# A change to a kernel

A Trainium2 kernel in raw Bass. Each change is traced through the code before it is run; then its result is given, and at the end why.

## The inputs

From the reference program:

~~~python
D_MODEL = 1024
BATCH = 1
SEQ = 512
DEPTH = 2
N_MIXERS = 2
N_A_LAYERS = (DEPTH + 1) // 2
N_B_LAYERS = DEPTH // 2
GDN_HEADS = 8
GDN_DK = 128
GDN_DV = 128
GDN_CONV = 4
GDN_CHUNK = 64
GDN_HK = GDN_HEADS * GDN_DK
GDN_HV = GDN_HEADS * GDN_DV
GDN_IN = 2 * GDN_HK + 2 * GDN_HV + 2 * GDN_HEADS
GDN_CONV_CH = 2 * GDN_HK + GDN_HV
DSW_GROUPS = ((128, 1), (512, 4), (2048, 16))
DSW_N_GROUPS = len(DSW_GROUPS)
DSW_HEADS = 8
DSW_DH = 64
DSW_HG = DSW_HEADS * DSW_DH
DSW_IN = 3 * DSW_N_GROUPS * DSW_HG
REL_BUCKETS = 32
REL_MAX_DIST = 2048
REL_HEADS = DSW_N_GROUPS * DSW_HEADS
FFN_HIDDEN = -(-8 * D_MODEL // (3 * 256)) * 256
RMS_EPS = 1e-6
HEAD_DIM = 64
ROPE_THETA = 10000.0
NORM_EPS = 1e-6
NEG = -1e30
BRANCH_W = D_MODEL // 2
N_BRANCH = 4
NSA_HEADS = BRANCH_W // HEAD_DIM
NSA_KV = 2
NSA_R = NSA_HEADS // NSA_KV
CMP_LEN = 32
CMP_STRIDE = 16
CMP_HIDDEN = 256
SEL_LEN = 64
SEL_TOPK = 16
NSA_WINDOW = 512
SEL_Q_CHUNK = 32
FORCE_BONUS = 1e3
SWA_KV = 2
Q_BLOCK = 128
def setup_inputs(seed=0):
    out = dict(first_inputs(seed))
    for name, value in second_inputs(seed + 1).items():
        if name != "x":
            out[name + "_2"] = value
    return out
def setup_inputs(seed=0):
    import zlib
    import numpy as np
    out = dict(_drawn_inputs(seed))
    spreads = {}
    factors = {'norm_mix': 2.973,
     'gdn_out_norm': 4.472,
     'dsw_q_norm': 27.738,
     'dsw_k_norm': 21.986,
     'swa_sinks_2': 200.0,
     'conv_b_2': 200.0,
     'conv_ln_b_2': 200.0,
     'ffn_conv_b_2': 69.671,
     'norm_ffn': 6.61,
     'rel_bias': 3.225,
     'norm_mix_pre_2': 4.893,
     'norm_mix_post_2': 28.946,
     'norm_ffn_pre_2': 13.969,
     'norm_ffn_post_2': 28.574,
     'nsa_cmp_pos_2': 60.165,
     'conv_ln_g_2': 64.0,
     'pool_scale_2': 11.294,
     'nsa_cmp_w1_2': 2.726}
    for name, (base, spread) in spreads.items():
        noise = np.random.default_rng([zlib.crc32(name.encode()), seed]).standard_normal(out[name].shape)
        drawn = base * np.exp(spread * noise) if base else spread * noise
        out[name] = jnp.asarray(drawn.astype(out[name].dtype))
    for name, factor in factors.items():
        out[name] = (out[name] * factor).astype(out[name].dtype)
    return out
~~~

## The kernel

This version passes the check below. Parts that the changes do not touch are left out, as marked.

~~~python
import math
from contextlib import ExitStack, contextmanager
import numpy as np
import concourse.bass as bass
from concourse import mybir
from concourse.alu_op_type import AluOpType as ALU
F32 = mybir.dt.float32
ACT = mybir.ActivationFunctionType
AX = mybir.AxisListType
ds = bass.ds
P = 128
S = 512
D = 1024
KT = D // P
TT = S // P
# ... lines 16 to 23 left out
WG, WH, WD = 3, 8, 64
WHG = WH * WD
DILATIONS = (1, 4, 16)
# ... lines 27 to 30 left out
BW = 512
# ... lines 32 to 38 left out
def bucket_of(dist):
    exact = BUCKETS // 2
    d = np.maximum(dist, 1).astype(np.float32)
    scaled = np.log(d / np.float32(exact)) / np.float32(math.log(2048 / exact))
    large = exact + (scaled * np.float32(BUCKETS - exact)).astype(np.int32)
    return np.where(dist < exact, dist, np.minimum(large, BUCKETS - 1))
def constant_tables():
    p = np.arange(P)
    row, col = p[:, None], p[None, :]
# ... lines 48 to 56 left out
    t["chunkmask"] = ((row // GC == col // GC) & (row <= col)) * 1.0
    t["resets"] = np.broadcast_to((np.arange(S) % GC != 0) * 1.0, (GH, S))
    t["hot8"] = np.eye(GH)
    hot = []
    for dil, off in ((1, 0), (4, 0), (16, 0), (1, P)):
        limit = 31 if dil == 16 else P
        dist = 127 - np.arange(256) + off
        valid = (dist >= 0) & (dist <= limit) & (np.arange(256) < 255)
        b = np.where(valid, bucket_of(np.maximum(dist, 0) * dil), BUCKETS)
        hot.append((np.arange(BUCKETS + 1)[:, None] == b[None, :]) * 1.0)
# ... lines 67 to 74 stand in the diff
    t["sin"] = np.sin(ang) * np.where(p % 64 < 32, -1.0, 1.0)[:, None]
    t["swap"] = ((row // 64 == col // 64) & ((row - col) % 64 == 32)) * 1.0
    t["band"] = np.concatenate([np.where(col > row, 0.0, NEG), np.where(col <= row, 0.0, NEG)], 1)
    end = np.arange(NCMP) * CMP_STRIDE + CMP_LEN - 1
    seen = [end[None, :] <= (i * P + row) for i in range(TT)]
    t["cmpadd"] = np.concatenate([np.where(m, 0.0, NEG) for m in seen], 1)
    t["cmpmul"] = np.concatenate(seen, 1) * 1.0
    t["poolinv"] = np.broadcast_to(
        np.concatenate([1.0 / np.minimum(np.arange(16) + 1, w) for w in POOLW]), (P, 64))
    return {k: np.ascontiguousarray(v, dtype=np.float32) for k, v in t.items()}
# ... lines 85 to 94 left out
class Links:
    def __init__(self, engine, sem, base=0):
        self.engine, self.sem, self.base, self.n = engine, sem, base, 0
    def do(self, instruction):
        self.n += 1
        instruction.then_inc(self.sem, 1)
        self.engine.wait_ge(self.sem, self.base + self.n)
class Core:
    def __init__(self, nc, ctx, ins, out):
        self.nc, self.ins, self.out = nc, ins, out
# ... lines 105 to 109 left out
        sb = lambda name, shape: ctx.enter_context(nc.sbuf_tensor(name, shape, F32))
# ... lines 111 to 113 left out
        self.slots = [sb(f"weight_slot{i}", [P, SLOT]) for i in range(2)]
# ... lines 115 to 119 left out
        self.ident = sb("ident", [P, P])
# ... lines 121 to 126 left out
        self.ps = ctx.enter_context(nc.psum_tensor("psum", [P, 8, 512], F32))
        self.places = {}
    def next_sems(self):
        return list(self.banks[1 - self.turn])
    def const(self, name, rows=P):
        w = TABLES[name].shape[1]
        return self.ins["constants"][0:rows, PLACES[name]:PLACES[name] + w]
    def column(self, name, n=0):
        return self.places[name] + n
    @contextmanager
    def stage(self, **buffers):
        self.turn ^= 1
        bank, used = self.banks[self.turn], self.banks[1 - self.turn]
        numbers = [s.num for s in used]
        assert numbers == list(range(numbers[0], numbers[0] + BANK))
        with ExitStack() as ctx:
            made = [ctx.enter_context(self.nc.sbuf_tensor(f"{k}_{self.nc.next_id()}", list(v), F32))
                    for k, v in buffers.items()]
            block = ctx.enter_context(self.nc.Block(no_gpsimd_drain=True))
            @block.gpsimd
# ... lines 147 to 157 stand in the diff
    if not first:
        pe.sem_inc(done, 2)
    with pe.Fori(0, steps // 2) as i:
        for s in range(2):
            pe.wait_ge(loaded[s], i * (16 * dmas) + (landed + 16 * dmas))
            pe.wait_ge(freed, i * 2 + (first + s + 1))
            for t in range(tiles):
# ... lines 165 to 170 left out
def columns(w, n0, n):
    return w.rearrange("(k p) n -> p k n", p=P)[:, :, ds(n0, n)]
def set_up(c, ring, w_ab, resets, scalars):
    nc, ins = c.nc, c.ins
    rows = []
    def vectors(name, ap, half=None):
        rows.append((name, ap, half))
    def flat(name):
# ... lines 179 to 191 left out
    loads, at = [], 0
    for name, ap, _ in rows:
# ... lines 194 to 196 left out
        for part, c0, w in parts:
# ... lines 198 to 209 left out
    with c.stage(x_rows=[P, TT, D]) as (block, sems, x_rows):
        (cond_loaded, vecs_loaded, cleared, turned, copied, cond_ready, squared, rooted) = sems[:8]
# ... lines 212 to 216 left out
        def _(pool):
            nc.gpsimd.memset(vec_rows[:, 7, :], 0.0).then_inc(cleared, 1)
            nc.gpsimd.memset(c.eps[:, :], EPS).then_inc(cleared, 1)
        @block.sync
        def _(sp):
            sp.dma_start(cond_rows[:, :], ins["c"].rearrange("a (k p) -> (a k) p", p=P)).then_inc(cond_loaded, 16)
            sp.dma_start(c.ident[:, :], c.const("ident")).then_inc(cond_loaded, 16)
            for t in range(TT):
                sp.dma_start(x_rows[:, t, :], ins["x"][0, t * P:(t + 1) * P, :]).then_inc(x_loaded[t], 16)
            ada.load(sp, ring, 0)
            sp.wait_ge(cleared, 1)
            for tile, r, k, c0, w, src in late:
                sp.dma_start(vec_rows[r:r + k, tile, c0:c0 + w], src).then_inc(c.vecs_late, 16)
            sp.wait_ge(c.ada_loaded[ADA_FIRST - 1], 16)
            for n in range(len(ring), ADA_FIRST + len(ring)):
                sp.wait_ge(ada.multiplied, n - len(ring) + 1)
                ada.load(sp, ring, n)
# ... lines 234 to 305 left out
    def __init__(self, c, sems, rows=5, columns=7):
        self.c, self.rows, self.columns = c, rows, columns
        self.spaced, self.multiplied, self.kept, self.turned, self.biased = sems
# ... lines 309 to 349 left out
    def __init__(self, c, sems, diagonal, gain, shift=None, bank=0):
        self.c, self.diagonal, self.gain, self.shift, self.bank = c, diagonal, gain, shift, bank
        self.diagonal_ready, self.spread, self.scaled, self.ready = sems
# ... lines 353 to 375 left out
class RowStats:
    def __init__(self, c, sems, square, total, inverse, bank=1):
        self.c, self.square, self.total, self.inverse, self.bank = c, square, total, inverse, bank
        self.squared, self.summed, self.turned, self.rooted = sems
    def spread(self, pe, diagonal_ready):
# ... lines 381 to 389 left out
    def root(self, act):
# ... lines 391 to 394 left out
    def tensor(self, pe):
# ... lines 396 to 400 left out
        last.then_inc(self.turned, 1)
    def begin(self, dve):
        dve.sem_inc(self.summed, 1)
        self.c.nc.vector.memset(self.total[:, :], 0.0).then_inc(self.summed, 1)
    def add_tile(self, dve, n, s):
        dve.wait_ge(self.squared, n + 1)
        dve.wait_ge(self.summed, n + 2)
        self.c.nc.vector.tensor_tensor(self.total[:, :], self.total[:, :], self.square[:, s, :], ALU.add).then_inc(self.summed, 1)
    def invert(self, dve):
        dve.wait_ge(self.rooted, 1)
        self.c.nc.vector.tensor_copy(self.c.energy[:, :], self.c.ps[:, self.bank, 0:TT])
        return self.c.nc.vector.reciprocal(self.inverse[:, :], self.c.small[:, 0, :])
def modulated(c, layer, half):
    gain, shift = (layer * 2 + half) * KT, modulation(c, layer, 3 * half)
    return lambda k: c.gains[:, gain + k:gain + k + 1], lambda k: c.mod[:, shift + k:shift + k + 1]
class ProjectOut:
    def __init__(self, c, load, kt, moving, loaded, done, freed, **before):
# ... lines 418 to 427 stand in the diff
    def vector(self, dve, finish, stats):
        stats.begin(dve)
        with dve.Fori(0, KT // 2) as i:
            for s in range(2):
                dve.wait_ge(self.done, i * 2 + (self.first + s + 3))
                finish(i * 2 + s, self.c.ps[:, 4 * s, :]).then_inc(self.freed, 1)
                stats.add_tile(dve, i * 2 + s, s)
        stats.invert(dve)
    def scalar(self, act, stats):
        for n in range(KT):
            act.wait_ge(self.freed, self.first + n + 3)
            stats.square_tile(act, n, n % 2, self.c.x[:, n, :])
        stats.root(act)
def project_out(c, w, kt, moving, finish):
    with c.stage(square=[P, 2, S], total=[P, S]) as (block, sems, square, total):
        out = ProjectOut(c, lambda n: columns(w, n * P, P), kt, moving, sems[0:2], sems[2], sems[3])
# ... lines 444 to 450 stand in the diff
            stats.tensor(pe)
        @block.scalar
        def _(act):
            out.scalar(act, stats)
        @block.vector
        def _(dve):
            dve.sem_inc(out.freed, 2)
            out.vector(dve, finish, stats)
# ... lines 459 to 462 left out
class SevenProducts:
# ... lines 464 to 473 left out
        self.loaded = sems[0:2]
        self.before = 0
        self.folded, self.half_done, self.done, self.combined, self.t_in, self.t_hidden, self.multiplied, self.link = sems[2:10]
    def block(self, slot, b, kc=4):
        return slot[:, b * 512:b * 512 + kc * P]
    def operand(self, hidden, name, k):
        at = {"b11": 0, "b21": 0, "b22": 1, "t3": 1}
        if name in at:
            far = name in ("b21", "b22")
            of = self.hidden if hidden else self.c.h
# ... lines 484 to 488 left out
    def sync(self, sp, load_in, load_out, ahead=False):
# ... lines 490 to 533 left out
        def products(s, bank, hidden, k0, kc, begin, end, folds, first=False):
# ... lines 535 to 615 left out
def swiglu(c, layer, ahead=None):
    nc = c.nc
    w_in, w_out = c.ins["w_ffn_in"][layer, :, :], c.ins["w_ffn_out"][layer, :, :]
    with c.nc.sbuf_tensor(f"ffn_hidden{layer}", [P, FT, S], F32) as hidden:
        with c.stage(gate=[P, 2, S], up=[P, 2, S], diagonal=[P, S], square=[P, 2, S], sums_in=[P, 3, KT // 2, S // 2],
                     sums_hidden=[P, 3, FT // 2, S // 2], work=[P, 3, S // 2]) as (
                block, sems, gate, up, diagonal, square, sums_in, sums_hidden, work):
            gated, added, inverted, diagonal_ready = sems[10:12] + sems[20:22]
# ... lines 624 to 627 left out
            def _(sp):
                ffn.sync(sp, lambda n0, g: columns(w_in, n0 + g * F1, P), lambda n0, k0, kc: columns(w_out, n0, P)[:, k0:k0 + kc, :])
                if ahead is not None:
                    sp.dma_start(ahead, columns(c.ins["w_ada"][1, :, :], 0, 512)).then_inc(c.ada_loaded[0], 16)
                if layer == DEPTH - 1:
                    first_attend_weights(c, sp, 0, ffn.done)
            @block.gpsimd
            def _(pool):
                ffn.gpsimd(pool)
            @block.tensor
            def _(pe):
                norm.tensor(pe)
                ffn.tensor(pe, norm.ready)
                stats.tensor(pe)
                if layer == DEPTH - 1:
                    stats.spread(pe, diagonal_ready)
            @block.scalar
            def _(act):
                norm.scalar(act)
                with act.Fori(0, FT // 2) as i:
                    for s in range(2):
                        act.wait_ge(ffn.combined, i * 8 + (4 * s + 12))
                        nc.scalar.activation(gate[:, s, :], gate[:, s, :], ACT.Silu).then_inc(gated, 1)
                for m in range(ffn.PAIRS):
                    for t in range(2):
                        act.wait_ge(added, 2 * m + t + 1)
                        stats.square_tile(act, 2 * m + t, t, c.x[:, m + t * ffn.PAIRS, :])
                stats.root(act)
            @block.vector
            def _(dve):
# ... lines 658 to 678 left out
                inverse = stats.invert(dve)
# ... lines 680 to 682 left out
def write_out(c):
    nc = c.nc
    with c.stage(x_rows=[P, TT, D]) as (block, sems, x_rows):
        turned, copied, stored = sems[:3]
        @block.tensor
        def _(pe):
            for b in range(8):
                t, half = b // 2, b % 2
                for j in range(4):
                    last = nc.tensor.transpose(c.ps[:, b, j * P:(j + 1) * P],
                                               c.x[:, half * 4 + j, t * P:(t + 1) * P], c.ident[:, :])
                last.then_inc(turned, 1)
        @block.vector
        def _(dve):
            for b in range(8):
                dve.wait_ge(turned, b + 1)
                nc.vector.tensor_copy(x_rows[:, b // 2, (b % 2) * 512:(b % 2 + 1) * 512], c.ps[:, b, :]).then_inc(copied, 1)
        @block.sync
        def _(sp):
            for t in range(TT):
                sp.wait_ge(copied, 2 * t + 2)
                sp.dma_start(c.out[0, t * P:(t + 1) * P, :], x_rows[:, t, :]).then_inc(stored, 16)
            sp.wait_ge(stored, 16 * TT)
# ... lines 706 to 708 left out
    with c.stage(stacked=[P, S], work=[GH, 4, S], root=[P, S]) as (block, sems, stacked, work, root):
# ... lines 710 to 721 left out
        def _(sp):
            for n in range(ADA_FIRST + N, ADA_TILES):
                sp.wait_ge(ada.multiplied, n - N - ADA_FIRST + 1)
                ada.load(sp, ring, n)
            head_weights(c, sp, 0, 0, c.first_head)
        @block.gpsimd
        def _(pool):
            nc.gpsimd.memset(stacked[:, :], 0.0).then_inc(cleared, 1)
# ... lines 730 to 810 left out
def gdn_heads(c, st, decay_rows, decay_cols):
    nc, w = c.nc, c.ins["gdn_w_in"][0, :, :]
    G, E, B = range(3)
    with c.stage(two_qkv=[P, 2, 3, S], root=[P, 2, S], picks=[GH, 2, P], hot=[GH, GH], chunkmask=[P, P]) as (
            block, sems, two_qkv, root, picks, hot, chunkmask):
        square = root
# ... lines 817 to 821 left out
        loaded = (load0, load1)
# ... lines 823 to 825 left out
        def _(sp):
            sp.dma_start(hot[:, :], c.const("hot8", GH)).then_inc(consts, 16)
            sp.dma_start(chunkmask[:, :], c.const("chunkmask")).then_inc(consts, 16)
            head_weights(c, sp, 1, 1, loaded[1])
            with sp.Fori(1, GH // 2) as i:
                for s in range(2):
                    n = i * 2 + s
                    sp.wait_ge(projected, n * TILES + TILES)
                    head_weights(c, sp, n, s, loaded[s])
# ... lines 835 to 987 left out
def gdn_core(c, layer, st, tt, uu):
# ... lines 989 to 991 left out
    with c.stage(levels=[P, LEVELS, P], masked=[P, 2, S], pairs=[P, 2, S], inner=[P, 2, S], normed=[P, 2, S],
# ... lines 993 to 996 left out
        consts, t_begun = sems[28:30]
# ... lines 998 to 1002 left out
        square = pairs
# ... lines 1004 to 1007 left out
        def _(sp):
            sp.dma_start(levels[:, :, :], c.const("levels").rearrange("p (l n) -> p l n", l=LEVELS)).then_inc(consts, 16)
            sp.wait_ge(x_done, 2 + (LAST + 1) * GH)
            out.sync(sp)
# ... lines 1012 to 1033 left out
        def _(pe):
# ... lines 1035 to 1068 left out
            def keys(h):
                pe.wait_ge(u_ready, LAST * GH + (h + 1))
                if h >= 2:
                    pe.wait_ge(w_copied, h - 1)
                for t in range(1, TT):
                    at = slice(t * P, (t + 1) * P)
                    last = nc.tensor.matmul(c.ps[:, 6 + h % 2, at], st["kbg"][:, h, at], uu[:, h, at], start=True, stop=True)
                last.then_inc(w_done, 1)
# ... lines 1077 to 1098 left out
            def values(n, f):
# ... lines 1100 to 1104 left out
                for j in range(HALF):
                    h = f * HALF + j
                    to = c.ps[:, f, j * P:(j + 1) * P]
# ... lines 1108 to 1111 left out
            def outputs(n, f):
# ... lines 1113 to 1116 left out
                for j in range(HALF):
                    h = f * HALF + j
                    to = c.ps[:, 2 + f, j * P:(j + 1) * P]
# ... lines 1120 to 1217 left out
        def _(dve):
# ... lines 1219 to 1267 left out
            def gate(n, f):
                hs, at = slice(f * HALF, (f + 1) * HALF), slice(n * P, (n + 1) * P)
                gain = c.column("gdn_out_norm")
# ... lines 1271 to 1283 left out
def gated_deltanet(c, layer):
    nc = c.nc
    with ExitStack() as ctx:
        sb = lambda name, shape: ctx.enter_context(nc.sbuf_tensor(name, shape, F32))
# ... lines 1288 to 1292 left out
        with nc.sbuf_tensor("decay_rows", [GH, 3, S], F32) as rows, nc.sbuf_tensor("decay_cols", [P, TT, 4 * GH], F32) as cols:
            with (nc.sbuf_tensor("w_decay", [P, KT, 2 * GH], F32) as w_ab, nc.sbuf_tensor("resets", [GH, S], F32) as resets,
                  nc.sbuf_tensor("decay_scalars", [GH, 4], F32) as scalars):
# ... lines 1296 to 1299 left out
def window_biases(c, layer, scratch, biases, ring):
    nc = c.nc
    planes = ((0, 0), (1, 1), (2, 2), (3, 0))
    with c.stage(table=[BUCKETS + 1, WG * WH], hot=[BUCKETS + 1, 4, 256], rows=[WH, 4, 256],
                 classmask=[P, P], flip=[P, P], root=[P, S]) as (block, sems, table, hot, rows, classmask, flip, root):
        loaded, cleared, done, copied, stored, spread, flipped, turned = sems[:8]
# ... lines 1306 to 1313 left out
        def _(pool):
            nc.gpsimd.memset(table[BUCKETS:BUCKETS + 1, :], NEG).then_inc(cleared, 1)
        @block.sync
        def _(sp):
            sp.dma_start(table[0:BUCKETS, :], c.ins["rel_bias"]).then_inc(loaded, 16)
            sp.dma_start(hot[:, :, :], c.const("buckets", BUCKETS + 1).rearrange("b (g n) -> b g n", g=4)).then_inc(loaded, 16)
            sp.dma_start(classmask[:, :], c.const("classmask")).then_inc(loaded, 16)
            sp.dma_start(flip[:, :], c.const("flip")).then_inc(loaded, 16)
            sp.wait_ge(copied, 4)
            sp.dma_start(scratch.rearrange("g h n -> h g n"), rows[:, :, :]).then_inc(stored, 16)
            sp.wait_ge(stored, 16)
            for tile, plane in enumerate((3, 0, 1, 2)):
                src = bass.AP(tensor=scratch.tensor, offset=plane * WH * 256, ap=[[1, P], [256, WH], [1, P]])
                sp.dma_start(falling[:, :, tile, :], src).then_inc(spread, 16)
            first_window_weights(c, sp)
# ... lines 1329 to 1352 left out
        def _(act):
            act.wait_ge(loaded, 64)
            for i in range(1, ADA_FIRST):
                act.dma_start(ring[i], columns(c.ins["w_ada"][1, :, :], i * 512, 512)).then_inc(c.ada_loaded[i], 16)
            norm.scalar(act)
        @block.vector
        def _(dve):
# ... lines 1360 to 1371 left out
            last.then_inc(turned, 1)
            dve.wait_ge(turned, 1)
# ... lines 1374 to 1376 left out
def by_class(ap, dilation):
    return ap.rearrange("p (r i) -> p i r", r=dilation)
def by_token(ap, dilation):
    return ap.rearrange("p (i r) -> p i r", r=dilation)
def window_weights(c, engine, m, loaded):
    g, n, w = m // (WH // 2), m % (WH // 2), c.ins["dsw_w_in"][0, :, :]
    for part in (1, 0, 2):
        engine.dma_start(c.slots[(m + 1) % 2][:, part * D:(part + 1) * D].rearrange("p (k n) -> p k n", k=KT),
                         columns(w, n * P + (part * WG + g) * WHG, P)).then_inc(loaded, 16)
def first_window_weights(c, sp):
    window_weights(c, sp, 0, c.first_weights)
def window_attention(c, biases, o_groups, neg_max, sums, tile):
    nc = c.nc
# ... lines 1390 to 1402 stand in the diff
        Q, K, V, SUMS, SCORES, TURNED, OUT = 0, 1, 2, 3, 4, 6, 7
        column = lambda of, r: of[:, :].rearrange("p (g n a b) -> p g n a b", g=WG, n=NP, a=2)[:, r // 16, r // TT % NP, :, r % TT]
        def keys(r):
            b = r % TT
            two = r // (TT * NP) == 0 and b > 0
            return b, b - two, 1 + two
        @block.gpsimd
        def _(pool):
            for g in range(1, WG):
                for k in range(KT):
                    nc.gpsimd.tensor_copy(by_class(h_of[g][:, k, :], DILATIONS[g]), by_token(c.h[:, k, :], DILATIONS[g])
                                          ).then_inc(permuted, 1)
        @block.sync
        def _(sp):
            def load_half(j, half):
                if j:
                    sp.wait_ge(taken, 2 * (j - 1) + half + 1)
                w = columns(c.ins["w_ada"][1, :, :], (ADA_FIRST + j) * 512, 512)
                sp.dma_start(tile[:, half, :, :], w[:, half * (KT // 2):(half + 1) * (KT // 2), :]).then_inc(half_loaded[half], 16)
            window_weights(c, sp, 1, w_loaded[1])
            load_half(0, 0)
            load_half(0, 1)
            for m in range(2, NM):
                sp.wait_ge(v_projected, m - 1)
                if 3 <= m < ADA_REST + 2:
                    load_half(m - 2, 0)
                window_weights(c, sp, m, w_loaded[m % 2])
                if 3 <= m < ADA_REST + 2:
                    load_half(m - 2, 1)
        @block.tensor
        def _(pe):
            def weights(m, part, k):
# ... lines 1435 to 1486 left out
            def scores(r):
                m = r // TT
                b, first, nk = keys(r)
# ... lines 1490 to 1492 left out
                if r:
                    pe.wait_ge(exped, 2 * r)
# ... lines 1495 to 1499 left out
                last.then_inc(scored, 1)
            def attend(r):
                m = r // TT
                b, first, nk = keys(r)
                pe.wait_ge(turned_copied, r + 1)
                if b == 0:
                    pe.wait_ge(v_ready, m + 1)
                    if m:
                        pe.wait_ge(o_copied, m)
                for j in range(nk):
                    for a in range(2):
                        last = nc.tensor.matmul(c.ps[64 * a:64 * a + 64, OUT, b * P:(b + 1) * P],
                                                v_rows[:, m % 2, first + j, 64 * a:64 * a + 64], probs_t[:, r % 2, a * nk + j, :],
                                                start=(j == 0), stop=(j == nk - 1))
# ... lines 1514 to 1520 stand in the diff
                    a = j // nk
                    last = nc.tensor.transpose(c.ps[:, TURNED, j * P:(j + 1) * P],
                                               probs[:, r % 2, a, (j % nk) * P:(j % nk + 1) * P], c.ident[:, :])
                last.then_inc(turned, 1)
            project_keys(0, range(KT))
            project_queries(0)
# ... lines 1527 to 1560 left out
        def _(act):
# ... lines 1562 to 1582 left out
            def exponents(r):
                nk = keys(r)[2]
# ... lines 1585 to 1590 left out
            def copy_turned(r):
                nk = keys(r)[2]
# ... lines 1593 to 1616 left out
        def _(dve):
# ... lines 1618 to 1620 left out
            def invert(m):
# ... lines 1622 to 1624 left out
                if m:
                    dve.wait_ge(spread, m)
# ... lines 1627 to 1630 left out
            def normalise(m):
                dve.wait_ge(spread, m + 1)
                dve.wait_ge(kept, 2 * m + 1)
                k = k_two[:, m % 2, :]
                nc.vector.scalar_tensor_tensor(k, k, gain[:, :], c.ps[:, SUMS, :], ALU.mult, ALU.mult).then_inc(normed, 1)
            def maxima(r):
                m, n, g = r // TT, r // TT % NP, r // (TT * NP)
                b, _, nk = keys(r)
                dve.wait_ge(scored, r + 1)
                for a in range(2):
                    part = c.ps[:, SCORES + a, 0:nk * P]
                    nc.vector.scalar_tensor_tensor(part, part, root[:, m % 2, 8 + TT * a + b:9 + TT * a + b],
                                                   biases[:, 2 * n + a, g + 2 - nk:g + 2, :].rearrange("p j n -> p (j n)"),
                                                   ALU.mult, ALU.add).then_inc(biased, 1)
# ... lines 1645 to 1658 stand in the diff
                nc.vector.tensor_copy(by_token(o_groups[:, m, :], dil), by_class(c.ps[:, OUT, :], dil)).then_inc(o_copied, 1)
            def scale_part(r):
                j, b = r // TT, r % TT
                half = b // 2
                to = scaled[:, j % 2, :]
                if b % 2 == 0:
                    dve.wait_ge(half_loaded[half], 16 * (j + 1))
                if b == 0 and j >= 2:
                    dve.wait_ge(summed, 2 * j + 2)
                for k in range(2 * b, 2 * b + 2):
                    col, row = c.cond[:, k:k + 1], tile[:, half, k % (KT // 2), :]
                    if k == 0:
                        nc.vector.tensor_scalar(to, row, col, None, ALU.mult).then_inc(ada_link, 1)
                        continue
                    dve.wait_ge(ada_link, j * KT + k)
                    ins = nc.vector.scalar_tensor_tensor(to, row, col, to, ALU.mult, ALU.add).then_inc(ada_link, 1)
                dve.wait_ge(ada_link, j * KT + 2 * b + 2)
                if b % 2:
                    dve.sem_inc(taken, 1)
                if b == 3:
                    dve.sem_inc(ada_summed, 1)
            dve.wait_ge(gain_ready, 1)
            invert(0)
            normalise(0)
            for r in range(NR):
                m, b = r // TT, r % TT
                maxima(r)
                if b == 2 and m:
                    copy_out(m - 1)
                if b == 3 and m + 1 < NM:
# ... lines 1689 to 1695 stand in the diff
            at = c.column("b_ada") + 4 * (ADA_TILES + ADA_FIRST)
            nc.vector.tensor_tensor(c.mod[:, 4 * (ADA_TILES + ADA_FIRST):8 * ADA_TILES], raw[:, :], c.vec[:, at:at + 4 * ADA_REST],
                                    ALU.add).then_inc(ada_biased, 1)
            dve.wait_ge(ada_biased, 1)
# ... lines 1700 to 1764 stand in the diff
    with ExitStack() as ctx:
        sb = lambda name, shape: ctx.enter_context(nc.sbuf_tensor(name, shape, F32))
        o_groups, o = sb("o_groups", [P, WG * 4, S]), sb("o_windows", [P, 4, S])
        neg_max, sums = sb("neg_max", [P, WG * 32]), sb("sums", [P, WG * 32])
        with nc.sbuf_tensor("biases", [P, WH, 4, P], F32) as biases:
            with nc.sbuf_tensor("ada_tiles", [P, ADA_FIRST - 1, KT, 512], F32) as tiles:
                window_biases(c, layer, scratch, biases, [ahead] + [tiles[:, i, :, :] for i in range(ADA_FIRST - 1)])
            window_attention(c, biases, o_groups, neg_max, sums, ahead.rearrange("p (h k) n -> p h k n", h=2))
        window_combine(c, o_groups, neg_max, sums, o)
# ... lines 1774 to 1791 left out
CONV_SUMS = slice(21, 26)
# ... lines 1793 to 1802 left out
    sems = c.next_sems()
# ... lines 1804 to 1809 left out
def attend(c, layer, gates, w1, o_nsa, o_swa, sums_in):
# ... lines 1811 to 1821 left out
    RING = 3
# ... lines 1823 to 1828 left out
    with c.stage(w2=[P, 2, 2, 64], rope=[P, 2, S], band=[P, 2 * P],
# ... lines 1830 to 1833 left out
                 probs=[P, RING, 2, S], probs_t=[P, 2, 2, TT, P], stats=[P, 4, RING, 2, TT], gate_w=[P, KT, 24]) as (
# ... lines 1835 to 1844 left out
        loaded = (w0_loaded, w1_loaded)
        kc_weights = compressed_weights(c)
        after = c.next_sems()
        ahead = SevenSteps(c, after[CONV_SUMS], (after[LOAD0], after[LOAD1]), None, sums_in, None)
# ... lines 1849 to 1854 left out
        def _(sp):
# ... lines 1856 to 1858 left out
            def swap_halves(g, j):
                for i, t in enumerate(ROPED):
# ... lines 1861 to 1870 left out
                    for block_of in range(4):
                        to, at = 32 * block_of, 32 * (block_of ^ 1)
# ... lines 1873 to 1907 left out
        def _(pe):
# ... lines 1909 to 1984 left out
            for g in range(GROUPS):
# ... lines 1986 to 1992 left out
                for t in range(NR + 3):
# ... lines 1994 to 2034 left out
                    if t >= 3:
                        u = t - 3
                        w, tiles = rounds[u]
                        nk = key_tiles(w)
# ... lines 2039 to 2065 left out
        def _(act):
            def const(dst, src):
                act.dma_start(dst, src).then_inc(consts, 16)
# ... lines 2069 to 2100 left out
            for g in range(GROUPS):
# ... lines 2102 to 2106 left out
                for t in range(NR + 2):
                    if t >= 2:
                        u = t - 2
                        w, tiles = rounds[u]
                        rows, n, at = min(w, P), len(tiles) * key_tiles(w), 2 * (u % RING)
# ... lines 2112 to 2233 left out
        self.c, self.loaded, self.done, self.sums_in, self.work = c, loaded, done, sums_in, work
        self.folded, self.half_done, self.combined, self.t_in, self.link = sems
# ... lines 2236 to 2247 left out
        of = ((t1, b12, b11), (t2, b22, t1), (t3, b22, b12), (t4, b21, t2))
        if n in (1, 3):
            dve.wait_ge(self.t_in, (n + 1) // 2)
        to, a, b = of[n]
# ... lines 2252 to 2294 left out
def conv_pool_gates(c, layer, o_conv, o_pool, gates, sums_in):
    nc, w_in, w_gate = c.nc, c.ins["w_in_2"], c.ins["w_gate_2"]
    CT = BW // P
    PAD, PPAD = CONVW - 1, POOLW[-1] - 1
    GLU, POOL, SEVEN, STEPS = CT, CT // 2, 16, 22
    FIRST_GATE = GLU + POOL
    with c.stage(padded=[P, CT, PAD + S], windows=[P, 2, PPAD + S], poolinv=[P, 64],
                 sig=[P, 2, S], w_mix=[P, CT, P], work=[P, 3, S // 2]) as (
            block, sems, padded, windows, poolinv, sig, w_mix, work):
        square, root = padded, sig[:, 0, :]
# ... lines 2305 to 2308 left out
        loaded = (load0, load1)
# ... lines 2310 to 2493 left out
    def __init__(self, c, sems, out, gain, square, total, diagonal, next_norm=True):
        self.next_norm = next_norm
        self.c, self.out, self.gain, self.square, self.total, self.diagonal = c, out, gain, square, total, diagonal
# ... lines 2497 to 2548 left out
        link = Links(dve, self.link)
        r, rzz, two = (c.small[:, j, :] for j in (1, 2, 3))
        sums = c.ps[:, 1, 0:3 * TT].rearrange("p (q t) -> p q t", q=3)
# ... lines 2552 to 2581 left out
def merge_branches(c, layer, branches, gates, part):
    nc = c.nc
    NB, CT = 4, BW // P
    with c.stage(square=[P, 2, 3, S], total=[P, 3, S], root=[P, S]) as (block, sems, square, total, root):
        loaded, done, freed, gated, dve_link = sems[0:2], sems[2], sems[3], sems[4], sems[5]
        LINKS = 3
        next_cleared = sems[19]
        out = ProjectOut(c, lambda n: layer_columns(c.ins["w_o_2"], layer, n * P, P), KT, lambda k: gates[:, k, :], loaded, done,
                         freed, ready=freed, ready_from=2, first=KT, landed=16 * KT // 2)
        add = AddNormed(c, sems[6:19], out, layer_gain(c, "norm_mix_post_2", layer), square, total, root)
        @block.gpsimd
        def _(pool):
            pool.sem_inc(next_cleared, 1)
            add.gpsimd(pool)
        @block.scalar
        def _(act):
            add.scalar(act)
        @block.sync
        def _(sp):
            for n in range(1, KT):
                sp.wait_ge(done, n + 1)
                sp.dma_start(branch_tile(c, n % 2), branch_weights(c, layer, n)).then_inc(loaded[n % 2], 16)
            out.sync(sp)
            sp.wait_ge(next_cleared, 1)
            for s in range(2):
                sp.wait_ge(done, 2 * KT + 1 + s)
                for g in range(2):
                    sp.dma_start(SevenProducts.tile_in(c, s, g), layer_columns(c.ins["ffn_w_up_2"], layer, s * (FT // 2) * P + g * F2, P)
                                 ).then_inc(c.next_sems()[(LOAD0, LOAD1)[s]], 16)
        @block.tensor
        def _(pe):
            pe.sem_inc(done, 2)
            with pe.Fori(0, KT // 2) as i:
                for s in range(2):
                    pe.wait_ge(loaded[s], i * 16 + 16)
                    pe.wait_ge(freed, i * 2 + (s + 1))
                    for b in range(NB):
                        for k in range(CT):
                            last = nc.tensor.matmul(c.ps[:, 4 * s + b, :], c.slots[s][:, (b * CT + k) * P:(b * CT + k + 1) * P],
                                                    branches[b][:, k, :], start=(k == 0), stop=(k == CT - 1))
                    last.then_inc(done, 1)
            out.tensor(pe)
            add.tensor(pe)
# ... lines 2625 to 2665 left out
def conv_ffn(c, layer):
    nc = c.nc
    w_up, w_down = c.ins["ffn_w_up_2"], c.ins["ffn_w_down_2"]
    with c.nc.sbuf_tensor(f"conv_ffn_hidden{layer}", [P, FT, S], F32) as hidden:
        with c.stage(raw=[P, 2, 2, S], u=[P, 2, 2, S], square=[P, 2, 3, S], total=[P, 3, S], root=[P, S],
                     sums_in=[P, 3, KT // 2, S // 2], sums_hidden=[P, 3, FT // 2, S // 2], work=[P, 3, S // 2]) as (
                block, sems, raw, u, square, total, root, sums_in, sums_hidden, work):
# ... lines 2673 to 2681 left out
            def _(sp):
                ffn.sync(sp, lambda n0, g: layer_columns(w_up, layer, n0 + g * F2, P),
                         lambda n0, k0, kc: layer_columns(w_down, layer, n0, P)[:, k0:k0 + kc, :], ahead=True)
                if layer + 1 < DEPTH:
                    first_attend_weights(c, sp, layer + 1, ffn.done)
            @block.gpsimd
            def _(pool):
                ffn.gpsimd(pool)
                add.gpsimd(pool)
            @block.tensor
            def _(pe):
                norm.tensor(pe)
                ffn.tensor(pe, norm.ready)
                add.tensor(pe)
# ... lines 2696 to 2737 left out
def second_block(c):
    nc = c.nc
    for layer in range(DEPTH):
        with ExitStack() as ctx:
            sb = lambda name, shape: ctx.enter_context(nc.sbuf_tensor(f"{name}{layer}", shape, F32))
# ... lines 2743 to 2745 left out
            with nc.sbuf_tensor(f"nsa_gates{layer}", [P, TT, 24], F32) as nsa_gate, \
                    nc.sbuf_tensor(f"compress_w1_{layer}", [P, CMP_LEN // 2, CMP_HID], F32) as w1:
# ... lines 2748 to 2769 left out
    ins = {k[3:]: nc.dram_tensor(k, a.shape, F32, kind="ExternalInput").ap() for k, a in arrays.items()}
# ... lines 2771 to 2773 left out
~~~

## The check

Each version is built for the chip and then run in the instruction-level simulator with its race detector on. The run must end, and the outputs must be finite and agree with the reference within bounds. A version can fail by a data race, a semaphore race, a deadlock, NaN or inf, wrong values, a read of memory that it has not written, or a refusal by the build. The simulator fills memory that was never written with NaN and refuses most reads of bytes that still belong to an earlier tile.

## Change 1, to the kernel above

~~~diff
--- before.py
+++ after.py
@@ -67,8 +67,12 @@
     t["buckets"] = np.concatenate(hot, 1)
     t["classmask"] = np.where(row // 32 == col // 32, 0.0, NEG)
     t["flip"] = np.eye(P)[::-1]
-    pairs = [(np.arange(WH)[:, None] == 2 * j + col // 64) * 1.0 for j in range(4)]
-    t["pairsel"] = np.concatenate(pairs, 1)
+    order, of_tile = [], []
+    for dil in (4, 16):
+        per, i = P // (dil // 4), p % (P // (dil // 4))
+        order += [(((dil * i + b * dil // 4 + p // per) % P)[:, None] == col) * 1.0 for b in range(4)]
+        of_tile.append(((dil * i) // P)[:, None] == np.arange(4)[None, :])
+    t["order"] = np.concatenate(order + of_tile, 1) * 1.0
     inv = (1.0 / (np.float32(10000.0) ** (np.arange(0, 64, 2, dtype=np.float32) / np.float32(64)))).astype(np.float32)
     ang = np.arange(S, dtype=np.float32)[None, :] * inv[p % 32][:, None]
     t["cos"] = np.cos(ang)
@@ -147,11 +151,11 @@
             def _(pool):
                 pool.sem_clear(range(numbers[0], numbers[-1] + 1))
             yield (block, list(bank), *made)
-def stream_weights(sp, c, steps, loads, loaded, done, first=0):
-    with sp.Fori(0, steps // 2) as i:
+def stream_weights(sp, c, steps, loads, loaded, done, first=0, ahead=0):
+    with sp.Fori(0, (steps - ahead) // 2) as i:
         for s in range(2):
-            sp.wait_ge(done, i * 2 + (first + s + 1))
-            for dst, src in loads(i * 2 + s, c.slots[s]):
+            sp.wait_ge(done, i * 2 + (first + ahead + s + 1))
+            for dst, src in loads(i * 2 + (ahead + s), c.slots[s]):
                 sp.dma_start(dst, src).then_inc(loaded[s], 16)
 def multiply_steps(pe, c, steps, dmas, loaded, done, freed, tiles, kt, weights, moving, ready=None, ready_from=0,
                    first=0, landed=0):
@@ -418,10 +422,10 @@
         self.c, self.load, self.kt, self.moving = c, load, kt, moving
         self.loaded, self.done, self.freed, self.before = loaded, done, freed, before
         self.first = before.get("first", 0)
-    def sync(self, sp):
+    def sync(self, sp, ahead=0):
         stream_weights(sp, self.c, KT, lambda n, slot: [
             (slot[:, 0:self.kt * P].rearrange("p (k n) -> p k n", k=self.kt), self.load(n))],
-            self.loaded, self.done, self.first)
+            self.loaded, self.done, self.first, ahead)
     def tensor(self, pe):
         multiply_steps(pe, self.c, KT, 1, self.loaded, self.done, self.freed, 1, self.kt,
                        lambda slot, t, k: slot[:, k * P:(k + 1) * P], self.moving, **self.before)
@@ -444,7 +448,7 @@
         stats = RowStats(c, sems[4:8], square, total, c.rstd)
         @block.sync
         def _(sp):
-            out.sync(sp)
+            out.sync(sp, 2)
         @block.tensor
         def _(pe):
             out.tensor(pe)
@@ -1390,13 +1394,13 @@
     NP = WH // 2
     NM, NR = WG * NP, WG * NP * TT
     with c.stage(square=[P, 2, S], root=[P, 2, 16], diagonal=[P, 2, S], q_two=[P, 2, S], k_two=[P, 2, S], v_rows=[P, 2, TT, P],
-                 probs=[P, 2, 2, 2 * P], probs_t=[P, 2, 4, P], inverse=[P, 2, 2], gain=[P, 1], h_four=[P, KT, S],
+                 probs=[P, 2, 2, 2 * P], probs_t=[P, 2, 4, P], gain=[P, 1], h_four=[P, KT, S],
                  h_sixteen=[P, KT, S], scaled=[P, 2, 512], raw=[P, 4 * ADA_REST]) as (
-            block, sems, square, root, diagonal, q_two, k_two, v_rows, probs, probs_t, inverse, gain, h_four, h_sixteen,
+            block, sems, square, root, diagonal, q_two, k_two, v_rows, probs, probs_t, gain, h_four, h_sixteen,
             scaled, raw):
         (w0, w1, projected, v_projected, squared, kept, summed, rooted, inverted, diagonal_ready, spread, normed,
-         v_ready, scored, biased, maxed, exped, inverse_ready, weighed, turned, turned_copied, attended, o_copied,
-         permuted, gain_ready, near_loaded, far_loaded, taken, ada_link, ada_summed, ada_biased) = sems[:31]
+         v_ready, scored, biased, maxed, exped, turned, turned_copied, attended, o_copied,
+         permuted, gain_ready, near_loaded, far_loaded, taken, ada_link, ada_summed, ada_biased) = sems[:29]
         w_loaded = (w0, w1)
         half_loaded = (near_loaded, far_loaded)
         h_of = (c.h, h_four, h_sixteen)
@@ -1514,7 +1518,7 @@
                 last.then_inc(attended, 1)
             def turn(r):
                 b, first, nk = keys(r)
-                pe.wait_ge(weighed, r + 1)
+                pe.wait_ge(exped, 2 * r + 2)
                 if r:
                     pe.wait_ge(turned_copied, r)
                 for j in range(2 * nk):
@@ -1645,14 +1649,6 @@
                 dve.wait_ge(biased, 2 * r + 2)
                 nc.vector.tensor_reduce(column(neg_max, r), c.ps[:, SCORES:SCORES + 2, 0:nk * P], AX.X, ALU.max,
                                         negate=True).then_inc(maxed, 1)
-            def weigh(r):
-                nk = keys(r)[2]
-                dve.wait_ge(exped, 2 * r + 2)
-                nc.vector.reciprocal(inverse[:, r % 2, :], column(sums, r)).then_inc(inverse_ready, 1)
-                dve.wait_ge(inverse_ready, r + 1)
-                p = probs[:, r % 2, :, 0:nk * P]
-                nc.vector.tensor_tensor(p, p, inverse[:, r % 2, :].unsqueeze(2).to_broadcast([P, 2, nk * P]), ALU.mult
-                                        ).then_inc(weighed, 1)
             def copy_out(m):
                 dil = DILATIONS[m // NP]
                 dve.wait_ge(attended, TT * m + TT)
@@ -1689,7 +1685,6 @@
                     invert(m + 1)
                 if m < ADA_REST:
                     scale_part(r)
-                weigh(r)
                 if b == 3 and m + 1 < NM:
                     normalise(m + 1)
             copy_out(NM - 1)
@@ -1700,65 +1695,101 @@
             modulated_gain(c, 1, 1)
 def window_combine(c, o_groups, neg_max, sums, o):
     nc = c.nc
-    with c.stage(lse=[P, WG, WH, TT], rows=[WH, WG, S], top=[WH, S], total=[WH, S], pairsel=[WH, 4, P],
-                 part=[P, 2, S]) as (block, sems, lse, rows, top, total, pairsel, part):
-        consts, log_ready, lse_ready, turned, dve_link, exped, weighed, spread, scaled = sems[:9]
+    WO = 8 * P
+    with c.stage(order=[P, WO + 8], mine=[P, 2, TT, 2, WH, TT], weights=[P, WG, TT, WH], top=[P, TT, WH], total=[P, TT, WH],
+                 wide=[P, 2, WG, TT, 2, 64], part=[P, 3, S]) as (block, sems, order, mine, weights, top, total, wide, part):
+        (consts, masked, ordered, dve_link, differed, exped, weighed, widened, spread, scaled, added, pool_added, next_cleared) = sems[:13]
+        SPREAD, NB = 2, 6
+        by_pair = weights[:, :, :, :].rearrange("p g b (j a) -> p j g b a", a=2)
         @block.sync
         def _(sp):
-            sp.dma_start(pairsel[:, :, :], c.const("pairsel", WH).rearrange("h (j n) -> h j n", j=4)).then_inc(consts, 16)
+            sp.dma_start(order[:, :], c.const("order")).then_inc(consts, 16)
+            sp.wait_ge(next_cleared, 1)
+            first_out_weights(c, sp)
+        @block.gpsimd
+        def _(pool):
+            pool.sem_inc(next_cleared, 1)
+            for pair in range(4):
+                pool.wait_ge(added, pair + 1)
+                nc.gpsimd.tensor_tensor(o[:, pair, :], o[:, pair, :], part[:, 1 + pair % 2, :], ALU.add).then_inc(pool_added, 1)
+            pool.wait_ge(pool_added, 4)
+        @block.tensor
+        def _(pe):
+            pe.wait_ge(consts, 16)
+            for g in range(2):
+                pe.wait_ge(masked, 2 * g + 2)
+                for b in range(TT):
+                    last = nc.tensor.matmul(c.ps[:, g, 0:64], order[:, (4 * g + b) * P:(4 * g + b + 1) * P],
+                                            mine[:, g, :, :, :, b].rearrange("p t v h -> p (t v) h"), start=(b == 0), stop=(b == TT - 1))
+                last.then_inc(ordered, 1)
+            for pair in range(4):
+                pe.wait_ge(widened, pair + 1)
+                for g in range(WG):
+                    n = pair * WG + g
+                    if n >= NB:
+                        pe.wait_ge(scaled, n - NB + 1)
+                    for b in range(TT):
+                        last = nc.tensor.matmul(c.ps[:, SPREAD + n % NB, b * P:(b + 1) * P],
+                                                wide[:, pair % 2, g, b, :, :].rearrange("p a n -> p (a n)"), c.ident[:, :],
+                                                start=True, stop=True)
+                    last.then_inc(spread, 1)
         @block.scalar
         def _(act):
-            nc.scalar.activation(lse[:, :, :, :], sums[:, :].rearrange("p (g h b) -> p g h b", g=WG, h=WH), ACT.Ln).then_inc(log_ready, 1)
-            for g in range(WG):
-                act.wait_ge(lse_ready, 2 + g)
-                nc.scalar.activation(rows[:, g, :], rows[:, g, :], ACT.Exp).then_inc(exped, 1)
-        @block.tensor
-        def _(pe):
-            pe.wait_ge(lse_ready, 1)
-            for g in range(WG):
-                for b in range(TT):
-                    last = nc.tensor.transpose(c.ps[0:WH, g, b * P:(b + 1) * P], lse[:, g, :, b], c.ident[:, :])
-                last.then_inc(turned, 1)
-            pe.wait_ge(consts, 16)
-            pe.wait_ge(weighed, WG)
-            n = 0
+            act.wait_ge(differed, WG)
+            nc.scalar.activation(weights[:, :, :, :], weights[:, :, :, :], ACT.Exp).then_inc(exped, 1)
             for pair in range(4):
-                for g in range(WG):
-                    if n >= 4:
-                        pe.wait_ge(scaled, n - 3)
-                    nc.tensor.matmul(c.ps[:, 3 + n % 4, :], pairsel[:, pair, :], rows[:, g, :], start=True, stop=True).then_inc(spread, 1)
-                    n += 1
+                act.wait_ge(weighed, 1)
+                if pair >= 2:
+                    act.wait_ge(spread, WG * (pair - 1))
+                nc.scalar.activation(wide[:, pair % 2, :, :, :, :].rearrange("p g b a n -> p (g b a) n"),
+                                     weights[:, :, :, 2 * pair:2 * pair + 2].rearrange("p g b a -> p (g b) a").unsqueeze(3)
+                                     .to_broadcast([P, WG * TT, 2, 64]).rearrange("p x a n -> p x a n"), ACT.Copy).then_inc(widened, 1)
         @block.vector
         def _(dve):
             link = Links(dve, dve_link)
-            dve.wait_ge(log_ready, 1)
-            nc.vector.tensor_tensor(lse[:, :, :, :], lse[:, :, :, :], neg_max[:, :].rearrange("p (g h b) -> p g h b", g=WG, h=WH),
-                                    ALU.subtract).then_inc(lse_ready, 1)
+            of = (neg_max, sums)
+            def group(v, g):
+                if g == 0:
+                    return of[v][:, 0:32].rearrange("p (h b) -> p b h", h=WH)
+                return c.ps[:, g - 1, 0:64].rearrange("p (b v h) -> p v b h", b=TT, v=2)[:, v, :, :]
+            dve.wait_ge(consts, 16)
+            for g in range(2):
+                for v in range(2):
+                    nc.vector.tensor_tensor(mine[:, g, :, v, :, :].rearrange("p t h b -> p t (h b)"),
+                                            of[v][:, 32 * (g + 1):32 * (g + 2)].unsqueeze(1).to_broadcast([P, TT, 32]),
+                                            order[:, WO + 4 * g:WO + 4 * g + 4].unsqueeze(2).to_broadcast([P, TT, 32]), ALU.mult
+                                            ).then_inc(masked, 1)
+            dve.wait_ge(ordered, 1)
+            link.do(nc.vector.tensor_tensor(top[:, :, :], group(0, 0), group(0, 1), ALU.min))
+            dve.wait_ge(ordered, 2)
+            link.do(nc.vector.tensor_tensor(top[:, :, :], top[:, :, :], group(0, 2), ALU.min))
             for g in range(WG):
-                dve.wait_ge(turned, g + 1)
-                ins = nc.vector.tensor_copy(by_token(rows[:, g, :], DILATIONS[g]), by_class(c.ps[0:WH, g, :], DILATIONS[g]))
-                link.do(ins)
-            link.do(nc.vector.tensor_tensor(top[:, :], rows[:, 0, :], rows[:, 1, :], ALU.max))
-            link.do(nc.vector.tensor_tensor(top[:, :], top[:, :], rows[:, 2, :], ALU.max))
-            for g in range(WG):
-                nc.vector.tensor_tensor(rows[:, g, :], rows[:, g, :], top[:, :], ALU.subtract).then_inc(lse_ready, 1)
-            dve.wait_ge(exped, WG)
-            link.do(nc.vector.tensor_tensor(total[:, :], rows[:, 0, :], rows[:, 1, :], ALU.add))
-            link.do(nc.vector.tensor_tensor(total[:, :], total[:, :], rows[:, 2, :], ALU.add))
-            link.do(nc.vector.reciprocal(total[:, :], total[:, :]))
-            for g in range(WG):
-                nc.vector.tensor_tensor(rows[:, g, :], rows[:, g, :], total[:, :], ALU.mult).then_inc(weighed, 1)
-            n = 0
+                nc.vector.tensor_tensor(weights[:, g, :, :], top[:, :, :], group(0, g), ALU.subtract).then_inc(differed, 1)
+            dve.wait_ge(exped, 1)
+            link.do(nc.vector.tensor_tensor(total[:, :, :], weights[:, 0, :, :], group(1, 0), ALU.mult))
+            for g in range(1, WG):
+                link.do(nc.vector.tensor_tensor(top[:, :, :], weights[:, g, :, :], group(1, g), ALU.mult))
+                link.do(nc.vector.tensor_tensor(total[:, :, :], total[:, :, :], top[:, :, :], ALU.add))
+            link.do(nc.vector.reciprocal(total[:, :, :], total[:, :, :]))
+            flat = weights[:, :, :, :].rearrange("p g b h -> p g (b h)")
+            nc.vector.tensor_tensor(flat, flat, total[:, :, :].rearrange("p b h -> p (b h)").unsqueeze(1).to_broadcast([P, WG, TT * WH]),
+                                    ALU.mult).then_inc(weighed, 1)
             for pair in range(4):
                 for g in range(WG):
+                    n = pair * WG + g
                     dve.wait_ge(spread, n + 1)
-                    if g == 0:
-                        nc.vector.tensor_tensor(o[:, pair, :], o_groups[:, pair, :], c.ps[:, 3 + n % 4, :], ALU.mult).then_inc(scaled, 1)
-                    else:
-                        nc.vector.tensor_tensor(part[:, g - 1, :], o_groups[:, g * 4 + pair, :], c.ps[:, 3 + n % 4, :], ALU.mult).then_inc(scaled, 1)
-                        dve.wait_ge(scaled, n + 1)
-                        link.do(nc.vector.tensor_tensor(o[:, pair, :], o[:, pair, :], part[:, g - 1, :], ALU.add))
-                    n += 1
+                    if g == 2 and pair >= 2:
+                        dve.wait_ge(pool_added, pair - 1)
+                    to = (o[:, pair, :], part[:, 0, :], part[:, 1 + pair % 2, :])[g]
+                    nc.vector.tensor_tensor(to, o_groups[:, g * 4 + pair, :], c.ps[:, SPREAD + n % NB, :], ALU.mult).then_inc(scaled, 1)
+                dve.wait_ge(scaled, WG * pair + WG)
+                nc.vector.tensor_tensor(o[:, pair, :], o[:, pair, :], part[:, 0, :], ALU.add).then_inc(added, 1)
+                dve.wait_ge(added, pair + 1)
+def out_weights(c, n):
+    return columns(c.ins["dsw_w_out"][0, :, :], n * P, P)
+def first_out_weights(c, sp):
+    for n in range(2):
+        sp.dma_start(c.slots[n][:, 0:WHG].rearrange("p (k n) -> p k n", k=WHG // P), out_weights(c, n)).then_inc(c.next_sems()[n], 16)
 def dilated_attention(c, layer, ahead):
     nc = c.nc
     scratch = nc.dram_tensor("bias_rows", (4, WH, 256), F32, kind="Internal").ap()
~~~

### Trace

1. The diff, hunk by hunk.
 - Constants: `pairsel` goes; `order` comes, [128, 8*128+8].
 - `stream_weights` and `ProjectOut.sync` gain `ahead`; `project_out` passes 2.
 - `window_attention`: `inverse` and two semaphores go, `sems[:29]`.
 - `turn` waits on `exped` in place of `weighed`; `weigh` and its call go.
 - `window_combine` is rewritten: PSUM banks 0-1 and 2-7, new buffers, thirteen semaphores, slots 0 and 1 preloaded through `c.next_sems()`.

2. Table `order`. A class-order position is q = b*128+p = r*(512/dil)+i, for token i*dil+r. Dilation 4: r=b, i=p, token 4p+b; the code gives `(4*p + b) % P`, tile `4p // P`, and b<4 cannot change the tile. Dilation 16: 32 positions per class, r = 4b+p//32, i = p%32, token 16i+4b+p//32; `per` is 32 and the code gives the same. The remainder is at most 15, so the tile is `16*i // 128`. Eight 128-wide blocks plus two 4-wide ones make 1032 columns, which equals `WO + 8`. The table is right.

3. Streaming with `ahead=2`. `done` starts at 2 from `pe.sem_inc(done, 2)`. The loop has (8-2)//2 = 3 trips. Trip 0, s=0 waits `done` 3, which step 0 reaches, and loads n=2 into slot 0. Trip 1, s=0 waits 5 and loads n=4. Trip 2, s=1 waits 8 (step 5 finished) and loads n=7. Each `loaded[s]` receives four DMAs: one early, three in the loop; the tensor side waits 16, 32, 48, 64. Other callers keep `ahead=0`. The counts agree.

4. Who raises the early `loaded`? `first_out_weights` writes `c.slots[n][:, 0:WHG]`, four k-blocks of 128, and increments `c.next_sems()[n]`; `project_out` takes `sems[0:2]`. Can the clear wipe these increments? The stage's Pool body clears the other bank, then `pool.sem_inc(next_cleared, 1)`, and SP waits for it before the DMAs. The next stage toggles the bank and clears the one just used. Lines 1774-1791, where `project_out` is called, are left out. On the printed lines the handover closes.

5. Attention without `weigh`. The unpacking lists 12 names to `normed`, 9 to `o_copied`, 8 to `ada_biased`: 29, as sliced. `turn(r)` waits `exped` 2r+2, both head halves. At r=0 that is 2, at the last, r=47, it is 96. The removed waits were DVE on `exped` and on `inverse_ready`, and PE on `weighed`. Did DVE's `exped` wait protect the SCORES banks? `maxima(r+1)` waits `scored` r+2, and `scores(r+1)` waits `exped` 2(r+1), so exponentials of r have finished before either write. The `neg_max` columns differ by r. The reuse of `probs[:, r % 2]` lies in lines 1585-1590, left out and unchanged; they cannot name `weighed`, which no longer exists. With DVE no longer writing `probs`, one accessor is gone.

6. Values. `o_groups` now holds unnormalised sums O_g. `top` is the minimum of `neg_max`, so `top - neg_max_g` is max_g minus the overall maximum, at most 0. Weights are exp of that, divided by the sum of w_g*sums_g. The product with O_g is the same softmax combination. The largest group has weight 1 and a sum of at least 1, so the reciprocal is safe.

7. Reordering on PE. `mine[p,g,t,v,h,b]` is the statistic times the tile mask, four instructions, each raising `masked`; PE waits 2 then 4. For each g, four matmuls with `start=(b == 0)` accumulate in bank g, 64 columns ordered (t, v, h). `group(v, g)` reads (b v h) with b as tile: the same order. The moving operand is viewed [P,8,8] against output [P,64]; both hold 64 elements per partition. `column` puts head 2n+a at (h b), so `group(v, 0)` also agrees. DVE reads bank 0 after `ordered` 1 while PE writes bank 1, a different bank; bank 1 is read after `ordered` 2. Each `tensor_tensor` takes at most one PSUM input, as the Trainium skill's PSUM page demands.

8. DVE links. `top` and `total` chains go through `link.do`, which waits after each. The subtracts into `weights` raise `differed` to 3; ACT waits 3, exponentiates in place, raises `exped`; DVE waits 1. The overwrite of `top` afterwards follows its last readers through that chain. The division raises `weighed`, on which ACT waits.

9. Widening on ACT. Output is [P,24,64]; input [P,12,2,64], stride 8 then 1 then 0. Does the element order agree? (g b) a n against (g b a) n: yes, 1536 elements each. The ranks differ; whether the builder compares shapes is unstated, and nothing printed refuses it. `wide[pair%2]` is rewritten for pair 2 after `spread` 3, and for pair 3 after 6: the matmuls of pairs 0 and 1. Closed.

10. Spreading. `wide` as stationary and `c.ident` as moving give out[(a n), token], four 128-column pieces filling one bank. `start=True` on each clears bits, not data, by the Trainium skill's PSUM page, and nothing accumulates, so the packing is sound. Bank 2+n%6: n=6 reuses bank 2 after `scaled` 1; n=11 reuses bank 7 after `scaled` 6. DVE raises `scaled` in n order and reads after `spread` n+1.

11. Sum on DVE and Pool. Pair 0: three products, `scaled` 3, DVE adds `part[:, 0, :]`, `added` 1, then waits for it; Pool adds `part[:, 1, :]`. Pair 2 rewrites that part after `pool_added` 1, pair 3 the other after 2. `part[:, 0, :]` is rewritten only after `added` is waited on. Pool touches SBUF only, and ends by waiting `pool_added` 4. No wait points back to a later event, so no cycle appears.

12. Space. New buffers take 4128+2048+384+128+128+12288+6144 = 25248 bytes against about 16768 before, while `biases` and the attention stage buffers are released. Not a concern.

13. Weighing. No fault is met on the printed lines. The riskiest accesses are the preload on the next semaphore bank, closed by `sp.wait_ge(next_cleared, 1)`, and Pool's in-place add on `o`, closed by `pool.wait_ge(added, pair + 1)`. The remaining doubt is a shape check of the build on the views of steps 7 and 9. The forecast is a pass.

Verdict before the run: it passes the check (chance of passing: 77 in 100).

### Result

The version passed the check. It also gave the right result on a Trainium2 chip.

## Why change 1 passed

A near version failed with a semaphore race:

~~~text
SemaphoreRace: SP (I-7177) increments semaphore 163:bank1_0 from 0 to 16 but is not ordered after Pool (I-7173), which cleared it: on hardware the increment may land before that and be discarded.
~~~

From that version to this one:

~~~diff
--- before.py
+++ after.py
@@ -1699,5 +1699,5 @@
     with c.stage(order=[P, WO + 8], mine=[P, 2, TT, 2, WH, TT], weights=[P, WG, TT, WH], top=[P, TT, WH], total=[P, TT, WH],
                  wide=[P, 2, WG, TT, 2, 64], part=[P, 3, S]) as (block, sems, order, mine, weights, top, total, wide, part):
-        (consts, masked, ordered, dve_link, differed, exped, weighed, widened, spread, scaled, added, pool_added) = sems[:12]
+        (consts, masked, ordered, dve_link, differed, exped, weighed, widened, spread, scaled, added, pool_added, next_cleared) = sems[:13]
         SPREAD, NB = 2, 6
         by_pair = weights[:, :, :, :].rearrange("p g b (j a) -> p j g b a", a=2)
@@ -1705,7 +1705,9 @@
         def _(sp):
             sp.dma_start(order[:, :], c.const("order")).then_inc(consts, 16)
+            sp.wait_ge(next_cleared, 1)
             first_out_weights(c, sp)
         @block.gpsimd
         def _(pool):
+            pool.sem_inc(next_cleared, 1)
             for pair in range(4):
                 pool.wait_ge(added, pair + 1)
~~~

The change loads the first two output weight tiles early, inside `window_combine`. Their completions increment `c.next_sems()[n]`, semaphores of the bank the next stage will use, and each `stage` has Pool clear that other bank with `pool.sem_clear`.

An increment that lands before the clear is discarded. `project_out` would then wait on `loaded` for a count that is short by 16, since `out.sync(sp, 2)` no longer loads steps 0 and 1. That consequence is not run.

The near version issued `first_out_weights(c, sp)` right after the `order` DMA, with no wait. The message names the pair: SP's increment of `bank1_0` from 0 to 16 and Pool's clear. The passing lines are `pool.sem_inc(next_cleared, 1)`, on the queue that did the clear, and `sp.wait_ge(next_cleared, 1)` ahead of the DMAs. `next_cleared` lies in the current bank, so this clear leaves it alone.

The rule, that an increment which a clear of its semaphore must not discard has to be ordered after that clear, comes from the message. `merge_branches` in the starting kernel holds the same pair of lines.

The rest holds by counts: three loop trips plus one early load give four increments of 16 per slot semaphore, and the 12 spreads reuse six banks behind `scaled`.

The trace in hindsight. The forecast was right. Step 4 decided it: it asked whether the clear could wipe the early increments and closed on `next_cleared`, the very lines the near version lacks. Step 3's counts support it.

Step 4 leaned on left-out lines for the `project_out` call, and step 5 on left-out lines for the reuse of `probs`. The clean run settles both for the simulator. Step 9's doubt over `[P,12,2,64]` against `[P,24,64]`, and step 7's over `[P,8,8]` against 64 columns, are settled too: the build took both views. The chip run gave the right result separately.

To carry over. When a stage starts a DMA whose completion increments a semaphore of the next stage's bank, check that the issuing engine first waits on a signal raised after the clear of that bank, and that the later loop's counts include the early load.
